# MoE combine moved into the expert loop: zero-filled result rows, a separate row block for the last expert, and re-laid-out result tiles

A Trainium2 kernel in raw Bass, reviewed for correctness before it was run.

## The reference

~~~python
import jax
import jax.numpy as jnp
from jax import lax
import numpy as np
D_MODEL = 1024
BATCH = 1
SEQ = 512
DEPTH = 1
CHUNK = 64
N_META = 16
PAD_FRONT = (-N_META) % CHUNK
CONV_DIM = D_MODEL
CONV_WIDTH = 31
M_HEADS = 4
M_DV = D_MODEL // M_HEADS
M_DK = M_DV // 2
M_DIM = M_HEADS * M_DV
QK_SCALE = M_DK ** -0.5
N_EXPERTS = 32
TOP_K = 4
D_FF = D_MODEL
SWIGLU_ALPHA = 1.702
SWIGLU_LIMIT = 7.0
MOE_BLOCK = 128
NORM_EPS = 1e-5
NEG_GATE = -1.0e4
GLU_OFF = 0
Q_OFF = GLU_OFF + 2 * CONV_DIM
K_OFF = Q_OFF + M_HEADS * M_DK
V_OFF = K_OFF + M_HEADS * M_DK
I_OFF = V_OFF + M_DIM
F_OFF = I_OFF + M_HEADS
O_OFF = F_OFF + M_HEADS
GC_OFF = O_OFF + M_DIM
GM_OFF = GC_OFF + D_MODEL
N_IN = GM_OFF + D_MODEL
kernel_name = 'hybrid_conformer_mlstm_moe_block'
def rms_norm(x, g):
    xf = x.astype(jnp.float32)
    y = xf * lax.rsqrt(jnp.mean(xf * xf, axis=-1, keepdims=True) + NORM_EPS)
    return (y * g.astype(jnp.float32)).astype(x.dtype)
def layer_norm(x, g, b):
    xf = x.astype(jnp.float32)
    mu = jnp.mean(xf, axis=-1, keepdims=True)
    var = jnp.mean(jnp.square(xf - mu), axis=-1, keepdims=True)
    y = (xf - mu) * lax.rsqrt(var + NORM_EPS)
    return (y * g.astype(jnp.float32) + b.astype(jnp.float32)).astype(x.dtype)
def conformer_conv(zc, dw_w, dw_b, ln_g, ln_b, pw_w, pw_b):
    a, gate = jnp.split(zc, 2, axis=-1)
    y = a * jax.nn.sigmoid(gate)
    y = lax.conv_general_dilated(
        y, dw_w[:, None, :].astype(y.dtype), window_strides=(1,),
        padding=[(CONV_WIDTH - 1, 0)], dimension_numbers=('NWC', 'WIO', 'NWC'),
        feature_group_count=CONV_DIM) + dw_b
    y = jax.nn.silu(layer_norm(y, ln_g, ln_b))
    return y @ pw_w + pw_b
def mlstm_chunkwise(q, k, v, ig, lf):
    bsz, nh, length, dk = q.shape
    dv = v.shape[-1]
    nc = length // CHUNK
    q = q.reshape(bsz, nh, nc, CHUNK, dk)
    k = k.reshape(bsz, nh, nc, CHUNK, dk)
    v = v.reshape(bsz, nh, nc, CHUNK, dv)
    ig = ig.reshape(bsz, nh, nc, CHUNK)
    b = jnp.cumsum(lf.reshape(bsz, nh, nc, CHUNK), axis=-1)
    g = b[..., -1]
    a = g[..., None] - b + ig
    m_loc = jnp.max(a, axis=-1)
    w = jnp.exp(a - m_loc[..., None])
    c_loc = jnp.einsum('bhcs,bhcsv,bhcsk->bhcvk', w, v, k)
    n_loc = jnp.einsum('bhcs,bhcsk->bhck', w, k)
    def step(carry, inp):
        c_st, n_st, m_st = carry
        c_l, n_l, m_l, g_c = inp
        m_new = jnp.maximum(g_c + m_st, m_l)
        s_old = jnp.exp(g_c + m_st - m_new)
        s_loc = jnp.exp(m_l - m_new)
        c_new = s_old[..., None, None] * c_st + s_loc[..., None, None] * c_l
        n_new = s_old[..., None] * n_st + s_loc[..., None] * n_l
        return (c_new, n_new, m_new), (c_st, n_st, m_st)
    init = (jnp.zeros((bsz, nh, dv, dk), jnp.float32),
            jnp.zeros((bsz, nh, dk), jnp.float32),
            jnp.zeros((bsz, nh), jnp.float32))
    xs = (jnp.moveaxis(c_loc, 2, 0), jnp.moveaxis(n_loc, 2, 0),
          jnp.moveaxis(m_loc, 2, 0), jnp.moveaxis(g, 2, 0))
    _, (c_prev, n_prev, m_prev) = lax.scan(step, init, xs)
    c_prev = jnp.moveaxis(c_prev, 0, 2)
    n_prev = jnp.moveaxis(n_prev, 0, 2)
    m_prev = jnp.moveaxis(m_prev, 0, 2)
    causal = jnp.tril(jnp.ones((CHUNK, CHUNK), dtype=bool))
    d_log = jnp.where(causal, b[..., :, None] - b[..., None, :] + ig[..., None, :], -jnp.inf)
    inter_log = b + m_prev[..., None]
    m_t = jnp.maximum(inter_log, jnp.max(d_log, axis=-1))
    s = jnp.einsum('bhctk,bhcsk->bhcts', q, k) * jnp.exp(d_log - m_t[..., None])
    inter_sc = jnp.exp(inter_log - m_t)
    num = (jnp.einsum('bhcts,bhcsv->bhctv', s, v)
           + inter_sc[..., None] * jnp.einsum('bhctk,bhcvk->bhctv', q, c_prev))
    den = jnp.sum(s, axis=-1) + inter_sc * jnp.einsum('bhctk,bhck->bhct', q, n_prev)
    h = num / jnp.maximum(jnp.abs(den), jnp.exp(-m_t))[..., None]
    return h.reshape(bsz, nh, length, dv)
def mlstm_branch(z, norm_g, out_w):
    bsz, length, _ = z.shape
    def to_heads(cols, dh):
        return cols.reshape(bsz, length, M_HEADS, dh).transpose(0, 2, 1, 3).astype(jnp.float32)
    q = to_heads(z[..., Q_OFF:K_OFF], M_DK) * QK_SCALE
    k = to_heads(z[..., K_OFF:V_OFF], M_DK)
    v = to_heads(z[..., V_OFF:I_OFF], M_DV)
    ig = z[..., I_OFF:F_OFF].astype(jnp.float32).transpose(0, 2, 1)
    lf = jax.nn.log_sigmoid(z[..., F_OFF:O_OFF].astype(jnp.float32)).transpose(0, 2, 1)
    pad4 = ((0, 0), (0, 0), (PAD_FRONT, 0), (0, 0))
    pad3 = pad4[:3]
    h = mlstm_chunkwise(jnp.pad(q, pad4), jnp.pad(k, pad4), jnp.pad(v, pad4),
                        jnp.pad(ig, pad3, constant_values=NEG_GATE), jnp.pad(lf, pad3))
    h = h[:, :, PAD_FRONT:].transpose(0, 2, 1, 3)
    h = h * lax.rsqrt(jnp.mean(h * h, axis=-1, keepdims=True) + NORM_EPS)
    h = h.reshape(bsz, length, M_DIM) * norm_g.astype(jnp.float32)
    o = jax.nn.sigmoid(z[..., O_OFF:GC_OFF])
    return (o * h.astype(z.dtype)) @ out_w
def moe_ffn(xt, router_w, router_b, w1, b1, w2, b2):
    n_tok, d = xt.shape
    logits = xt.astype(jnp.float32) @ router_w.astype(jnp.float32) + router_b.astype(jnp.float32)
    top_val, top_idx = lax.top_k(logits, TOP_K)
    gates = jax.nn.softmax(top_val, axis=-1).astype(xt.dtype)
    n_asg = n_tok * TOP_K
    flat_e = top_idx.reshape(-1)
    order = jnp.argsort(flat_e)
    sorted_e = flat_e[order]
    counts = jnp.bincount(flat_e, length=N_EXPERTS)
    padded = (counts + MOE_BLOCK - 1) // MOE_BLOCK * MOE_BLOCK
    grp_start = jnp.cumsum(counts) - counts
    pad_end = jnp.cumsum(padded)
    pad_start = pad_end - padded
    dest_sorted = (pad_start[sorted_e] + jnp.arange(n_asg) - grp_start[sorted_e]).astype(jnp.int32)
    n_blocks = -(-n_asg // MOE_BLOCK) + N_EXPERTS
    slot_tok = jnp.full((n_blocks * MOE_BLOCK,), n_tok, jnp.int32).at[dest_sorted].set(
        (order // TOP_K).astype(jnp.int32))
    blk_e = jnp.minimum(jnp.searchsorted(pad_end, jnp.arange(n_blocks) * MOE_BLOCK, side='right'),
                        N_EXPERTS - 1)
    x_ext = jnp.concatenate([xt, jnp.zeros((1, d), xt.dtype)], axis=0)
    xs = x_ext[slot_tok].reshape(n_blocks, MOE_BLOCK, d)
    def expert_block(args):
        xb, e = args
        hcat = xb @ w1[e] + b1[e]
        h_glu, h_lin = jnp.split(hcat, 2, axis=-1)
        h_glu = jnp.minimum(h_glu, SWIGLU_LIMIT)
        h_lin = jnp.clip(h_lin, -SWIGLU_LIMIT, SWIGLU_LIMIT)
        act = h_glu * jax.nn.sigmoid(SWIGLU_ALPHA * h_glu) * (h_lin + 1.0)
        return act @ w2[e] + b2[e]
    ys = lax.map(expert_block, (xs, blk_e)).reshape(n_blocks * MOE_BLOCK, d)
    dest = jnp.zeros((n_asg,), jnp.int32).at[order].set(dest_sorted).reshape(n_tok, TOP_K)
    return jnp.einsum('nk,nkd->nd', gates, ys[dest])
def setup_inputs(seed: int = 0) -> dict:
    key = jax.random.key(seed)
    ks = jax.random.split(key, 24)
    D = D_MODEL
    nrm = jax.random.normal
    b_in = 0.02 * nrm(ks[4], (DEPTH, N_IN), jnp.float32)
    b_in = b_in.at[:, F_OFF:O_OFF].add(jnp.linspace(3.0, 6.0, M_HEADS))
    return {
        'x': nrm(ks[0], (BATCH, SEQ, D), jnp.float32),
        'meta_tokens': nrm(ks[1], (N_META, D), jnp.float32),
        'norm_mix_g': 1.0 + 0.02 * nrm(ks[2], (DEPTH, D), jnp.float32),
        'w_in': nrm(ks[3], (DEPTH, D, N_IN), jnp.float32) * D ** -0.5,
        'b_in': b_in,
        'conv_dw_w': nrm(ks[5], (DEPTH, CONV_WIDTH, CONV_DIM), jnp.float32) * CONV_WIDTH ** -0.5,
        'conv_dw_b': 0.02 * nrm(ks[6], (DEPTH, CONV_DIM), jnp.float32),
        'conv_ln_g': 1.0 + 0.02 * nrm(ks[7], (DEPTH, CONV_DIM), jnp.float32),
        'conv_ln_b': 0.02 * nrm(ks[8], (DEPTH, CONV_DIM), jnp.float32),
        'conv_pw_w': nrm(ks[9], (DEPTH, CONV_DIM, D), jnp.float32) * CONV_DIM ** -0.5,
        'conv_pw_b': 0.02 * nrm(ks[10], (DEPTH, D), jnp.float32),
        'mlstm_norm_g': 1.0 + 0.02 * nrm(ks[11], (DEPTH, M_DIM), jnp.float32),
        'mlstm_out_w': nrm(ks[12], (DEPTH, M_DIM, D), jnp.float32) * M_DIM ** -0.5,
        'w_out': nrm(ks[13], (DEPTH, D, D), jnp.float32) * D ** -0.5,
        'norm_ffn_g': 1.0 + 0.02 * nrm(ks[14], (DEPTH, D), jnp.float32),
        'router_w': nrm(ks[15], (DEPTH, D, N_EXPERTS), jnp.float32) * D ** -0.5,
        'router_b': 0.01 * nrm(ks[16], (DEPTH, N_EXPERTS), jnp.float32),
        'expert_w1': nrm(ks[17], (DEPTH, N_EXPERTS, D, 2 * D_FF), jnp.float32) * D ** -0.5,
        'expert_b1': 0.02 * nrm(ks[18], (DEPTH, N_EXPERTS, 2 * D_FF), jnp.float32),
        'expert_w2': nrm(ks[19], (DEPTH, N_EXPERTS, D_FF, D), jnp.float32) * D_FF ** -0.5,
        'expert_b2': 0.02 * nrm(ks[20], (DEPTH, N_EXPERTS, D), jnp.float32),
        'final_norm_g': 1.0 + 0.02 * nrm(ks[21], (D,), jnp.float32),
    }
def reference(x, meta_tokens, norm_mix_g, w_in, b_in, conv_dw_w, conv_dw_b, conv_ln_g, conv_ln_b,
              conv_pw_w, conv_pw_b, mlstm_norm_g, mlstm_out_w, w_out, norm_ffn_g, router_w, router_b,
              expert_w1, expert_b1, expert_w2, expert_b2, final_norm_g):
    bsz, seq, d = x.shape
    meta = jnp.broadcast_to(meta_tokens.astype(x.dtype)[None], (bsz, N_META, d))
    h = jnp.concatenate([meta, x], axis=1)
    for l in range(DEPTH):
        u = rms_norm(h, norm_mix_g[l])
        z = u @ w_in[l] + b_in[l]
        conv_out = conformer_conv(z[..., GLU_OFF:Q_OFF], conv_dw_w[l], conv_dw_b[l], conv_ln_g[l],
                                  conv_ln_b[l], conv_pw_w[l], conv_pw_b[l])
        mlstm_out = mlstm_branch(z, mlstm_norm_g[l], mlstm_out_w[l])
        g_conv = jax.nn.sigmoid(z[..., GC_OFF:GM_OFF])
        g_mlstm = jax.nn.sigmoid(z[..., GM_OFF:N_IN])
        h = h + (g_conv * conv_out + g_mlstm * mlstm_out) @ w_out[l]
        u2 = rms_norm(h, norm_ffn_g[l])
        h = h + moe_ffn(u2.reshape(-1, d), router_w[l], router_b[l], expert_w1[l], expert_b1[l],
                        expert_w2[l], expert_b2[l]).reshape(h.shape)
    return rms_norm(h, final_norm_g)[:, N_META:]
_drawn_inputs = setup_inputs
def setup_inputs(seed=0):
    import zlib
    import numpy as np
    out = dict(_drawn_inputs(seed))
    spreads = {}
    factors = {'expert_b1': 5.495, 'expert_b2': 6.268, 'final_norm_g': 2.746}
    for name, (base, spread) in spreads.items():
        noise = np.random.default_rng([zlib.crc32(name.encode()), seed]).standard_normal(out[name].shape)
        drawn = base * np.exp(spread * noise) if base else spread * noise
        out[name] = jnp.asarray(drawn.astype(out[name].dtype))
    for name, factor in factors.items():
        out[name] = (out[name] * factor).astype(out[name].dtype)
    return out
~~~

## The kernel before

This version passed the check below.

Parts that the change does not touch are left out, as marked.

~~~python
import concourse.bass as bass
from concourse import mybir
from contextlib import ExitStack
import numpy as np
F32 = mybir.dt.float32
F32R = mybir.dt.float32r
BF16 = mybir.dt.bfloat16
I32 = mybir.dt.int32
U32 = mybir.dt.uint32
ACT = mybir.ActivationFunctionType
ALU = mybir.AluOpType
AX = mybir.AxisListType
P = 128
D = 1024
SEQ = 512
META = 16
NT = META + SEQ
HALF = NT // 2
KT = D // P
TT = SEQ // P
HEADS = 4
DV = D // HEADS
DK = DV // 2
VW = DV + 1
CHUNKS = TT + 1
CONV_W = 31
CONV_STEPS = CONV_W + 1
TAPS_GLU, TAPS_QK, TAPS_BEFORE_V, TAPS_BETWEEN_V = 6, 58, 16, 3
PADL = CONV_W - 1 - META
CIN = PADL + NT
QK_SCALE = DK ** -0.5
EPS = 1e-5
NE = 32
TOPK = 4
DFF = D
ALPHA = 1.702
LIMIT = 7.0
GRP = 256
GT = GRP // P
MASKED = 1.0e30
GATE_OFF = D
Q_OFF = 2 * D
K_OFF = Q_OFF + HEADS * DK
V_OFF = K_OFF + HEADS * DK
I_OFF = V_OFF + D
F_OFF = I_OFF + HEADS
O_OFF = F_OFF + HEADS
GC_OFF = O_OFF + D
GM_OFF = GC_OFF + D
F_ROW = 32
W_ROW, FLOOR_ROW = 32, 64
ROWS = 96
GLU_PAIR, QK_PAIR, V_PAIR, SIG_PAIR, PW_PAIR, OW_PAIR, WO_PAIR = 0, 4, 6, 8, 14, 16, 18
B_A, B_Q, B_SIG, LN_G, LN_B, PW_B, MN_G, DW_B = 0, 16, 24, 48, 56, 64, 72, 80
VEC_ROWS = 88
N_VECS = 12
SLOTS = 96
TG = SLOTS // 32
CG = 4
PASSES = -(-SEQ // SLOTS)
PARTS = 3
NONE = 1 << 14
RING = 12
W1C = KT
LATE = 3
RC = DFF * 2
SILU_TILES = ((0, 1, 2), (3, 4), (5, 6, 7), ())
PW_BANKS = (2, 3, 6, 7)
OW_BANKS = ((0, 1, 4, 5), (2, 3, 0, 1))
V_BANKS = (4, 5, 0, 1, 2)
GATES_AFTER = 4
def chunk_span(c):
    return (0, META) if c == 0 else (META + P * (c - 1), META + P * c)
def hybrid_block(nc, x, meta_tokens, norm_mix_g, w_in, b_in, conv_dw_w, conv_dw_b, conv_ln_g, conv_ln_b,
# ... lines 75 to 77 left out
    with ctx:
        def sem(name):
            return ctx.enter_context(nc.semaphore(name))
# ... lines 81 to 83 left out
        def at(name, shape, dt, offset):
            return nc.alloc_sbuf_tensor_at(name, shape, dt, offset=offset).ap()
        def size(shape, dt=F32):
            return -(-int(np.prod(shape[1:])) * mybir.dt.size(dt) // 32) * 32
        def take(name, shape, dt=F32):
            off = top[0]
            top[0] += size(shape, dt)
# ... lines 91 to 138 left out
        EVEN, ODD = 6, 7
# ... lines 140 to 153 left out
        GC, OG, GM = 0, KT, 2 * KT
# ... lines 155 to 181 left out
            ffn_at[0] += size(shape, dt)
            return at(name, shape, dt, off)
        u2 = in_stage("u2", [P, TT, D])
        assert ffn_at[0] <= stage_at + 2 * size([P, KT, GRP])
        last_g = at("last_g", [P, D], F32, ffn_at[0])
        one_hot = in_stage("one_hot", [P, TT, TOPK, NE])
        picked = in_stage("picked", [P, TT, TOPK, NE])
        mask = in_stage("mask", [P, TT, NE], BF16)
        place = in_stage("place", [P, TT, TOPK])
        dest = in_stage("dest", [P, TT * TOPK], I32)
        code = in_stage("code", [P, TT * TOPK], I32)
        expert_id = in_stage("expert_id", [P, NE])
        earlier = in_stage("earlier", [P, P], BF16)
        all_ones = in_stage("all_ones", [P, P], BF16)
        steps96 = in_stage("steps96", [P, PASSES - 1])
        no_code = in_stage("no_code", [SLOTS, PASSES * NE], I32)
        group_of = in_stage("group_of", [P, 1])
        token_of = in_stage("token_of", [SLOTS, PASSES * NE + 2], I32)
        row_of = in_stage("row_of", [P, TG, PASSES * NE + 1], I32)
# ... lines 201 to 211 left out
        y_out = in_stage("y_out", [P, TG, GRP])
        bias1 = in_stage("bias1", [P, 2, GRP])
        bias2 = in_stage("bias2", [P, GRP])
        u2T = in_stage("u2T", [P, 2, KT, P])
        bias_rest = in_stage("bias_rest", [PARTS * NE, 3 * D])
        bias_parts = in_stage("bias_parts", [PARTS * NE, 3 * D], BF16)
        expert_row = in_stage("expert_row", [PARTS * NE, NE + 1], BF16)
        row_pick = in_stage("row_pick", [PARTS * NE, 32], BF16)
        assert ffn_at[0] <= gates_at + chan
        y_in = at("y_in", [P, TT, TOPK, D], F32, ring_end - TT * TOPK * size([P, D]))
        u2_dram = nc.dram_tensor("u2_rows", [SEQ, D], F32).ap()
        y_dram = nc.dram_tensor("y_rows", [SEQ * TOPK * CG, GRP], F32).ap()
        table = nc.dram_tensor("slot_table", [PASSES * SLOTS * NE, 1], I32).ap()
        square_sum = small[:, 0:5]
        row_rstd = small[:, 5:10]
        minus_half = small[:, 10:11]
        if_bias = small[:, 11:12]
        m_prev = small[0:HEADS, 12:17]
        minus_m_end = small[0:HEADS, 17:22]
        den_inv = small[:, 22:26]
        head_square = small[:, 26:30]
# ... lines 233 to 240 left out
        banks = ctx.enter_context(nc.psum_tensor("banks", [P, 8, 512], F32)).ap()
# ... lines 242 to 270 left out
        moe_consts, mask_made, dest_made, table_set, table_written = sem("moe_consts"), sem("mask_made"), sem("dest_made"), sem("table_set"), sem("table_written")
        table_in, tables_made, passes_made, shifted, gate_exp = sem("table_in"), sem("tables_made"), sem("passes_made"), sem("shifted"), sem("gate_exp")
        ring_in = [sem(f"ring_in{c}") for c in range(RING)]
        ring_used = [sem(f"ring_used{c}") for c in range(RING)]
        xs_in, xs_used, xT_made, idx_step = sem("xs_in"), sem("xs_used"), sem("xT_made"), sem("idx_step")
        in_slot_made, rows_mm = sem("in_slot_made"), sem("rows_mm")
        hid_mm, glu_made, sig_made, actT_made = sem("hid_mm"), sem("glu_made"), sem("sig_made"), sem("actT_made")
        y_mm, y_made, y_stored, ffn_step = sem("y_mm"), sem("y_made"), sem("y_stored"), sem("ffn_step")
        bias_split, rows_in = sem("bias_split"), sem("rows_in")
        bias_in, bias_mm, bias_made = sem("bias_in"), sem("bias_mm"), sem("bias_made")
        y_loaded = [sem(f"y_loaded{i}") for i in range(TT + 1)]
        last_g_in, summed, out_made = sem("last_g_in"), sem("summed"), sem("out_made")
        PAIR_TICKS = 8
        def pair_tick(n, k):
            return n * PAIR_TICKS + (PAIR_TICKS + k)
        def w_source(stage_pair, s, j):
            m, a0, b0, step = {
                QK_PAIR: (w_in[0], Q_OFF, K_OFF, GRP),
                V_PAIR: (w_in[0], V_OFF, V_OFF + GRP, 2 * GRP),
# ... lines 290 to 298 left out
        SIG_OFFS = (GC_OFF, O_OFF, GM_OFF)
        IDX = 3 + TG
        ORDER = [TT] + list(range(TT))
        PARTS_OF_U = [(TT, 0)] + [(i, h) for i in range(TT) for h in range(2)]
# ... lines 303 to 305 left out
        def _(sp):
# ... lines 307 to 331 left out
            with nc.allow_non_contiguous_dma(reason="8 biases"):
                for r, off in ((0, I_OFF), (F_ROW, F_OFF)):
                    sp.dma_start(if_bias[r:r + HEADS], b2[off:off + HEADS].rearrange("(r c) -> r c", c=1)).then_inc(vecs_in, 16)
            sp.dma_start(vb_bc, b_in[:, V_OFF:V_OFF + D].to_broadcast([P, D])).then_inc(vb_in, 16)
            with sp.Fori(1, 4) as j:
                load_glu(j)
# ... lines 338 to 354 left out
            sp.wait_ge(h_lo_made, 2 * TT)
            sp.dma_start(h_res, x[0].rearrange("(i p) d -> p i d", p=P)).then_inc(res_in, 16)
            for c in range(4):
                load_chunk(0, c)
# ... lines 359 to 367 left out
            sp.dma_start(w_router, router_w[0].rearrange("(k p) e -> p k e", p=P)).then_inc(router_in, 16)
            sp.dma_start(rb_bc, router_b.to_broadcast([P, NE])).then_inc(router_in, 16)
            sp.dma_start(gf_bc, norm_ffn_g.to_broadcast([P, D])).then_inc(gf_in, 16)
            for i in range(TT):
                sp.wait_ge(u2_made, i + 1)
# ... lines 373 to 377 left out
            for m in range(PARTS):
                sp.dma_start(bias_rest[NE * m:NE * (m + 1), 0:2 * D], expert_b1[0]).then_inc(bias_in, 16)
                sp.dma_start(bias_rest[NE * m:NE * (m + 1), 2 * D:3 * D], expert_b2[0]).then_inc(bias_in, 16)
            sp.wait_ge(table_written, 16 * TT * TOPK)
            by_slot = table.rearrange("(q i e) o -> i q (e o)", i=SLOTS, e=NE)
            sp.dma_start(token_of[:, 0:PASSES * NE].rearrange("i (q e) -> i q e", e=NE), by_slot).then_inc(table_in, 16)
            for g in range(CG):
                for t in range(TG):
                    sp.dma_start(row_of[32 * g:32 * (g + 1), t, 0:PASSES * NE].rearrange("i (q e) -> i q e", e=NE),
                                 by_slot[32 * t:32 * (t + 1)]).then_inc(rows_in, 16)
            sp.dma_start(last_g, final_norm_g.rearrange("(a d) -> a d", a=1).to_broadcast([P, D])).then_inc(last_g_in, 16)
            def load_block(n, e):
                for c in range(RING):
                    if c in (W1C - 1, RING - 1):
                        sp.wait_ge(hid_mm if c < W1C else y_mm, n * TG)
                    else:
                        sp.wait_ge(ring_used[c], n)
                    load_chunk(e, c)
            with sp.Fori(1, NE) as e:
                load_block(e, e)
            sp.wait_ge(passes_made, 1)
            passes = sp.value_load(n_passes[0:1, 0:1], min_val=1, max_val=PASSES)
            with sp.If(passes > 1):
                with sp.Fori(1, passes) as q:
                    with sp.Fori(0, NE) as e:
                        load_block(q * NE + e, e)
            sp.wait_ge(y_stored, passes * (16 * TG * NE))
            results = y_dram.rearrange("(i p r) n -> i p (r n)", i=TT, p=P)
            for n, (i, a, b) in enumerate([(i, 0, TOPK) for i in range(TT - 1)] + [(TT - 1, 0, 2), (TT - 1, 2, TOPK)]):
                sp.dma_start(y_in[:, i, a:b], results[i].rearrange("p (k d) -> p k d", k=TOPK)[:, a:b]).then_inc(y_loaded[n], 16)
            for i in range(TT):
                sp.wait_ge(out_made, i + 1)
                sp.dma_start(out[0, P * i:P * (i + 1), :], h_res[:, i]).then_inc(stored, 16)
            sp.wait_ge(stored, 16 * TT)
        @block.gpsimd
        def _(pool):
            steps = [0]
            def chain(ins):
                steps[0] += 1
                ins.then_inc(pool_step, 1)
                pool.wait_ge(pool_step, steps[0])
            pool.sem_inc(head_out, 1)
# ... lines 420 to 422 left out
            nc.gpsimd.memset(ident, 0.0)
            chain(nc.gpsimd.memset(maskpos, 0.0))
            nc.gpsimd.affine_select(out=ident, in_=ident, compare_op=ALU.not_equal, fill=1.0, base=0,
                                    pattern=[[-1, P]], channel_multiplier=1).then_inc(consts_made, 1)
            nc.gpsimd.affine_select(out=maskpos, in_=maskpos, compare_op=ALU.is_ge, fill=MASKED, base=0,
                                    pattern=[[1, P]], channel_multiplier=-1).then_inc(consts_made, 1)
            nc.gpsimd.memset(mean_w, 1.0 / D).then_inc(consts_made, 1)
            nc.gpsimd.memset(conv_in[:, :, 0:PADL], 0.0).then_inc(consts_made, 1)
            nc.gpsimd.memset(gate_rows, 0.0).then_inc(consts_made, 1)
            nc.gpsimd.memset(keep_row, 1.0).then_inc(consts_made, 1)
            pool.wait_ge(ifw_zeroed, 1)
            with nc.allow_non_contiguous_dma(reason="4 columns of each row"):
                for off, col in ((I_OFF, 0), (F_OFF, F_ROW)):
                    pool.dma_start(wif[:, :, col:col + HEADS],
                                   w_in[0].rearrange("(k p) n -> p k n", p=P)[:, :, off:off + HEADS]).then_inc(ifw_in, 16)
            def rstd(rows, sums, to, n, done=None):
                chain(nc.gpsimd.tensor_scalar(to, sums, 1.0 / n, EPS, ALU.mult, ALU.add))
                ins = nc.gpsimd.tensor_tensor(to, to, minus_half[0:rows].to_broadcast([rows, to.shape[1]]), ALU.pow)
                if done is None:
                    chain(ins)
                else:
                    ins.then_inc(done, 1)
            for n, i in enumerate(ORDER):
                rows = P if i < TT else META
                pool.wait_ge(squared, n + 1)
                rstd(rows, square_sum[0:rows, i:i + 1], row_rstd[0:rows, i:i + 1], D, rstd_made)
            for s in range(2):
# ... lines 450 to 461 left out
            pool.wait_ge(var_made, 1)
            nc.gpsimd.tensor_tensor(ln_rstd, ln_rstd, minus_half.to_broadcast([P, TT]), ALU.pow).then_inc(rstd_bc_made, 1)
            split_pair(PW_PAIR - 1)
            for t in range(KT):
                pool.wait_ge(sig_out, OG + t + 1)
                og = gates[:, OG + t]
                nc.gpsimd.tensor_scalar(og, og, vec[:, MN_G + t:MN_G + t + 1], None, ALU.mult).then_inc(og_made, 1)
            split_pair(PW_PAIR)
            for i in range(TT):
                pool.wait_ge(h_squared, HEADS * (i + 1))
                rstd(P, head_square, head_rstd, DV)
                nc.gpsimd.tensor_tensor(head_scale, head_rstd, den_inv, ALU.mult).then_inc(h_scaled, 1)
            with pool.Fori(PW_PAIR + 1, WO_PAIR + 2) as n:
                split_pair(n)
            def ffn_norm(i):
                pool.wait_ge(squared, CHUNKS + i + 1)
                rstd(P, h_square[:, i:i + 1], h_rstd[:, i:i + 1], D, rstd_made)
            ffn_norm(0)
# ... lines 480 to 504 left out
            for m in range(TT * TOPK):
                pool.wait_ge(dest_made, m // TOPK + 1)
                pool.indirect_dma_start(out=table, out_offset=bass.IndirectOffsetOnAxis(ap=dest[:, m:m + 1], axis=0),
                                        in_=code[:, m:m + 1], in_offset=None).then_inc(table_written, 16)
            pool.wait_ge(tables_made, 1)
            for i in range(TT):
                pool.wait_ge(u2_stored[i], 16)
            def gather(n, copied):
                nc.gpsimd.tensor_copy(token_now, token_of[:, bass.ds(n, 1)]).then_inc(idx_step, 1)
                pool.wait_ge(idx_step, copied)
                carry_wait(0)
                pool.indirect_dma_start(out=xs, out_offset=None, in_=u2_dram,
                                        in_offset=bass.IndirectOffsetOnAxis(ap=token_now, axis=0),
                                        bounds_check=last_token, oob_is_err=False).then_inc(xs_in, 16)
            def carry_wait(i):
                nc.gpsimd.tensor_tensor(carrier[:, 1 + i:2 + i], carrier[:, 0:1], carrier[:, 0:1], ALU.add).then_inc(idx_step, 1)
            last_token = pool.to_reg(SEQ - 1)
            last_row = pool.to_reg(SEQ * TOPK * CG - 1)
            gather(1, 1)
            pool.wait_ge(tables_made, 2)
            passes = pool.value_load(n_passes[0:1, 0:1], min_val=1, max_val=PASSES)
            with pool.Fori(0, passes) as q:
                with pool.Fori(0, NE) as e:
                    n = q * NE + e
                    nc.gpsimd.tensor_copy(row_now, row_of[:, :, bass.ds(n, 1)].rearrange("p t o -> p (t o)")).then_inc(idx_step, 1)
                    pool.wait_ge(xs_used, n + 2)
                    gather(n + 2, n * IDX + 4)
                    for t in range(TG):
                        pool.wait_ge(y_made, n * TG + (t + 2))
                        carry_wait(1 + t)
                        pool.indirect_dma_start(out=y_dram, out_offset=bass.IndirectOffsetOnAxis(ap=row_now[:, t:t + 1], axis=0),
                                                in_=y_out[:, t], in_offset=None, bounds_check=last_row,
                                                oob_is_err=False).then_inc(y_stored, 16)
                    pool.wait_ge(y_stored, (n + 1) * (16 * TG))
            for i in range(TT):
                pool.wait_ge(squared, CHUNKS + TT + i + 1)
                rstd(P, f_square[:, i:i + 1], f_rstd[:, i:i + 1], D, rstd_made)
        X_BANKS = (3, 0)
# ... lines 543 to 550 left out
        def _(act):
            steps = [0]
            def chain(ins):
                steps[0] += 1
                ins.then_inc(act_step, 1)
                act.wait_ge(act_step, steps[0])
            act.dma_start(g_bc, norm_mix_g.to_broadcast([P, D])).then_inc(g_in, 16)
            def split_hi(n, s):
                act.wait_ge(w_in_sem[s], w_loads(n))
                act.wait_ge(mm_done, pair_tick(n, 8 if s else 2) - PAIR_TICKS)
                nc.scalar.activation(w_hi[:, s], stage[:, s], ACT.Copy).then_inc(w_hi_made[s], 1)
            for m, i in enumerate(ORDER):
# ... lines 563 to 565 left out
                if m:
                    act.wait_ge(squared, m)
                nc.scalar.activation(square_out[0:n], src, ACT.Square, accum_out=square_sum[0:n, i:i + 1]).then_inc(squared, 1)
            for j, (i, h) in enumerate(PARTS_OF_U):
                if j == 4:
# ... lines 571 to 599 left out
                act.wait_ge(m_rows, 1)
                for c in range(CHUNKS):
                    a, b = chunk_span(c)
                    nc.scalar.activation(gate_rows[W_ROW:W_ROW + HEADS, a:b], gate_rows[0:HEADS, a:b], ACT.Exp,
                                         bias=minus_m_end[:, c:c + 1]).then_inc(gate_rows_made, 1)
                    if c:
                        nc.scalar.activation(inter_row[:, a:b], m_row[:, a:b], ACT.Exp, scale=-1.0,
                                             bias=m_prev[:, c:c + 1]).then_inc(gate_rows_made, 1)
                nc.scalar.activation(gate_rows[FLOOR_ROW:FLOOR_ROW + HEADS], b_row, ACT.Exp, scale=-1.0).then_inc(gate_rows_made, 1)
            for ct in range(KT):
                n, s = ct // 2, ct % 2
                for h in range(2):
                    unit = 2 * ct + h
                    act.wait_ge(mm_done, pair_tick(n, (5 + 3 * h) if s else 1 + h))
                    if unit >= 2:
                        act.wait_ge(glu_out, unit - 1)
                    nc.scalar.activation(sg[:, h], banks[:, 2 * slot_of(unit) + 1, 0:HALF], ACT.Sigmoid,
                                         bias=vec[:, KT + ct:KT + ct + 1]).then_inc(glu_sig, 1)
                    if unit == GATES_AFTER - 1:
                        gate_inputs()
                    elif unit == GATES_AFTER:
                        forget_logs()
                split_hi(n + 1, s)
                if ct == GATES_AFTER:
                    gate_weights()
            for j in range(2):
                n = QK_PAIR + j
                for c in range(GT):
                    act.wait_ge(mm_done, pair_tick(n, 1 + c))
                    hd = 2 * j + c
                    nc.scalar.activation(q_sb[:, hd], banks[:, 4 + c], ACT.Identity, bias=q_bias[:, hd:hd + 1],
                                         scale=QK_SCALE).then_inc(qk_out, 1)
                split_hi(n + 1, 0)
                for c in range(GT):
                    act.wait_ge(mm_done, pair_tick(n, 5 + 3 * c))
# ... lines 635 to 660 left out
            act.wait_ge(conv_step, CONV_STEPS * KT)
            nc.scalar.activation(squares, conv, ACT.Square).then_inc(squares_made, 1)
            with act.Fori(2, 4) as j:
                sigmoid_pair(j)
# ... lines 665 to 692 left out
            for i in range(TT):
# ... lines 694 to 696 left out
                for h in range(HEADS):
                    nc.scalar.activation(banks[:, 4 + h, 0:DV], h_buf[i % 2][:, h], ACT.Square, scale=den_inv[:, h:h + 1],
                                         accum_out=head_square[:, h:h + 1]).then_inc(h_squared, 1)
                act.wait_ge(h_scaled, i + 1)
                act.wait_ge(h_squared, HEADS * (i + 1))
# ... lines 702 to 722 left out
            for i in range(TT):
                act.wait_ge(wo_out, TT + i + 1)
                nc.scalar.activation(u2[:, i], h_res[:, i], ACT.Square, accum_out=h_square[:, i:i + 1]).then_inc(squared, 1)
                if i:
                    u2T_part(act, i - 1)
# ... lines 728 to 730 left out
            act.wait_ge(shifted, 1)
            nc.scalar.activation(gate_w, gate_w, ACT.Exp).then_inc(gate_exp, 1)
            act.wait_ge(mm_done, pair_tick(WO_PAIR + 1, 8))
            for m in range(2):
# ... lines 735 to 742 left out
            def pick_rows(e):
                nc.scalar.activation(row_pick, expert_row[:, bass.ds(e, 1)].to_broadcast([PARTS * NE, 32]), ACT.Copy).then_inc(bias_made, 1)
            act.wait_ge(moe_consts, 3)
            pick_rows(0)
# ... lines 747 to 757 left out
                        act.wait_ge(glu_made, n * TG + (t + 1))
                        nc.scalar.activation(sig[:, t], hid[:, t, 0:GRP], ACT.Sigmoid, scale=ALPHA).then_inc(sig_made, 1)
                    for t in range(TG):
                        sigmoid(t)
                    act.wait_ge(xs_used, n + 2)
                    for m in range(2):
                        nc.scalar.activation(xT[:, 4 * m:4 * m + 4], banks[:, m, 0:4 * SLOTS].rearrange("p (k s) -> p k s", s=SLOTS),
                                             ACT.Copy).then_inc(xT_made, 1)
            for i in range(TT):
                act.wait_ge(summed, i + 1)
                nc.scalar.activation(y_in[:, i, 0], h_res[:, i], ACT.Square, accum_out=f_square[:, i:i + 1]).then_inc(squared, 1)
        @block.tensor
        def _(pe):
            def product(dst, stationary, moving, k):
                a, b = stationary
                c, d = moving
                for n, (l, r) in enumerate(((a, c), (b, c), (a, d))):
                    last = nc.tensor.matmul(dst, l, r, start=(k == 0 and n == 0), stop=(k == KT - 1 and n == 2))
                return last
            def weights(s, k, c):
                return w_hi[:, s, k, P * c:P * (c + 1)], w_lo[:, s, k, P * c:P * (c + 1)]
            def channel_tile(s, c, src, dst, span, ticks=None):
                hi, lo = src
                for k in range(KT):
# ... lines 782 to 786 left out
            main = slice(META, NT)
            pe.wait_ge(consts_made, 1)
            for j, (i, h) in enumerate(PARTS_OF_U):
                pe.wait_ge(scaled, (j + 1) // 2 + 1)
# ... lines 791 to 819 left out
            for ct in range(KT):
                s = ct % 2
                wait_weights(ct // 2, s)
                for h in range(2):
                    unit = 2 * ct + h
# ... lines 825 to 834 left out
            for j in range(2):
                for s in range(2):
                    wait_weights(QK_PAIR + j, s)
                    for c in range(GT):
# ... lines 839 to 844 left out
                        else:
# ... lines 846 to 849 left out
                            for h in range(2):
                                channel_tile(1, c, u, banks[:, 2 * c + h, 0:HALF], halves[h], 3 if h else None)
            def token_tile(s, src, dst, span, ticks=None):
                hi, lo = src
                for k in range(KT):
# ... lines 855 to 1144 left out
        def _(dve):
# ... lines 1146 to 1229 left out
            def take_v(j):
                if j == 0:
                    dve.wait_ge(vb_in, 16)
                for i in range(TT + 1):
                    dve.wait_ge(mm_done, pair_tick(V_PAIR + j, 3 + i + (i == TT)))
                    n, dst = (P, v_sb[:, i]) if i < TT else (META, v_meta)
                    nc.vector.tensor_tensor(dst[:, 2 * j:2 * j + 2, 0:DV], banks[0:n, V_BANKS[i]].rearrange("p (h v) -> p h v", v=DV),
                                            vb_bc[0:n, 512 * j:512 * (j + 1)].rearrange("p (h v) -> p h v", v=DV),
                                            ALU.add).then_inc(v_out, 1)
                    conv_on(TAPS_BETWEEN_V)
            chain(nc.vector.memset(v_sb[:, :, :, DV:VW], 1.0))
# ... lines 1241 to 1245 left out
            def head_probs(h):
# ... lines 1247 to 1254 left out
                dve.wait_ge(d_made, h + 1)
                nc.vector.tensor_tensor(probs[:, one], probs[:, one], banks[:, 3:4], ALU.mult).then_inc(head_out, 1)
            dve.wait_ge(cols_made, 1)
            head_probs(0)
            dve.wait_ge(conv_step, CONV_STEPS * KT)
            nc.vector.tensor_reduce(channel_sum, conv.rearrange("p k t -> p t k"), axis=AX.X, op=ALU.add).then_inc(summed_up, 1)
            head_probs(1)
            dve.wait_ge(ln_mm, 1)
            nc.vector.tensor_tensor(conv, conv, banks[:, 0:1].to_broadcast([P, KT, SEQ]), ALU.subtract).then_inc(centered, 1)
            dve.wait_ge(squares_made, 1)
            nc.vector.tensor_reduce(square_total, squares.rearrange("p k t -> p t k"), axis=AX.X, op=ALU.add).then_inc(summed_up, 1)
            with dve.Fori(2, 4) as h:
                head_probs(h)
            dve.wait_ge(ln_mm, 2)
            nc.vector.tensor_scalar(ln_rstd, banks[:, 0, 0:TT], EPS, None, ALU.add).then_inc(var_made, 1)
            dve.wait_ge(ln_mm, 3)
            for k in range(KT):
                nc.vector.tensor_tensor(conv[:, k], conv[:, k], banks[:, 0], ALU.mult).then_inc(normed, 1)
            def update_state(c):
                for h in range(HEADS):
# ... lines 1275 to 1278 left out
                    else:
                        dve.wait_ge(h_mm, HEADS * (c - 1) + h + 1)
                        nc.vector.scalar_tensor_tensor(out=state[:, h], in0=state[:, h], scalar=decay[:, h, c - 1:c], in1=src,
                                                       op0=ALU.mult, op1=ALU.add).then_inc(state_out, 1)
            def gated(i):
                dve.wait_ge(og_made, KT)
                for f in range(2):
                    dve.wait_ge(ht_mm, 2 * i + f + 1)
                    og = gates[:, OG + 4 * f:OG + 4 * f + 4, P * i:P * (i + 1)]
                    nc.vector.tensor_tensor(og, og, banks[:, f].rearrange("p (d t) -> p d t", t=P), ALU.mult).then_inc(ht_gated, 1)
            def split_rest(i):
                for f in range(2):
# ... lines 1291 to 1324 left out
            for j in range(2):
                for t in range(4):
                    dve.wait_ge(mm_done, pair_tick(PW_PAIR + j, (1 + t) if t < 2 else 3 * t - 1))
                    g = gates[:, GC + 4 * j + t]
                    nc.vector.scalar_tensor_tensor(out=g, in0=banks[:, PW_BANKS[t]], scalar=vec[:, PW_B + 4 * j + t:PW_B + 4 * j + t + 1],
                                                   in1=g, op0=ALU.add, op1=ALU.mult).then_inc(pw_out, 1)
            for j in range(2):
                for t in range(4):
                    n = 4 * j + t
                    dve.wait_ge(mm_done, pair_tick(OW_PAIR + j, (1 + t) if t < 2 else 3 * t - 1))
                    g, m = gates[:, GC + n], gates[:, GM + n]
                    nc.vector.tensor_tensor(m, m, banks[:, OW_BANKS[j][t]], ALU.mult).then_inc(ow_out, 1)
                    dve.wait_ge(ow_out, n + 1)
                    nc.vector.tensor_tensor(g, g, m, ALU.add).then_inc(mixed, 1)
                    dve.wait_ge(mix_hi_made, n + 1)
                    nc.vector.tensor_tensor(mix_lo[:, n], g, mix_hi[:, n].bitcast(F32), ALU.subtract).then_inc(mix_lo_made, 1)
            dve.wait_ge(res_in, 16)
            for j in range(2):
                for i in range(TT):
                    dve.wait_ge(mm_done, pair_tick(WO_PAIR + j, 3 + i if i < TT - 1 else 8))
                    r = h_res[:, i, 512 * j:512 * (j + 1)]
                    nc.vector.tensor_tensor(r, r, banks[:, 4 * (1 - j) + i], ALU.add).then_inc(wo_out, 1)
            dve.wait_ge(gf_in, 16)
            for i in range(TT):
                dve.wait_ge(rstd_made, CHUNKS + i + 1)
                nc.vector.scalar_tensor_tensor(out=u2[:, i], in0=h_res[:, i], scalar=h_rstd[:, i:i + 1], in1=gf_bc,
                                               op0=ALU.mult, op1=ALU.mult).then_inc(u2_made, 1)
            dve.wait_ge(router_in, 32)
            dve.wait_ge(moe_consts, 2)
            def choose(i):
# ... lines 1355 to 1361 left out
                with nc.allow_low_precision(reason="ones and zeros"):
                    nc.vector.tensor_reduce(mask[:, i], one_hot[:, i].rearrange("p k e -> p e k"), axis=AX.X, op=ALU.add).then_inc(mask_made, 1)
            def find_slots(i):
                dve.wait_ge(place_mm, i + 1)
                nc.vector.scalar_tensor_tensor(out=in_slot[:, i], in0=slot_no, scalar=banks[:, 2, 0:1],
                                               in1=mask[:, i, 0:1].to_broadcast([P, SLOTS]), op0=ALU.is_equal,
                                               op1=ALU.mult).then_inc(in_slot_made, 1)
                chain(nc.vector.tensor_tensor(picked[:, i], one_hot[:, i], banks[:, 2, 0:NE].unsqueeze(1).to_broadcast([P, TOPK, NE]),
                                              ALU.mult))
                chain(nc.vector.tensor_reduce(place[:, i], picked[:, i], axis=AX.X, op=ALU.add))
                nc.vector.scalar_tensor_tensor(out=dest[:, TOPK * i:TOPK * (i + 1)], in0=place[:, i], scalar=float(NE), in1=expert_f[:, i],
                                               op0=ALU.mult, op1=ALU.add).then_inc(dest_made, 1)
            for i in range(TT):
                choose(i)
                if i:
                    find_slots(i - 1)
            find_slots(TT - 1)
            nc.vector.tensor_tensor(gate_w, best[:, :, 0:TOPK], best[:, :, 0:1].to_broadcast([P, TT, TOPK]), ALU.subtract).then_inc(shifted, 1)
            dve.wait_ge(bias_split, 1)
            nc.vector.tensor_tensor(bias_rest, bias_rest, bias_parts, ALU.subtract).then_inc(bias_split, 1)
# ... lines 1382 to 1384 left out
            chain(nc.vector.tensor_reduce(count_max, over[:, 0:PASSES - 1], axis=AX.X, op=ALU.add))
            nc.vector.tensor_scalar(n_passes, count_max, 1.0, None, ALU.add).then_inc(passes_made, 1)
            dve.wait_ge(gate_exp, 1)
            chain(nc.vector.tensor_reduce(gate_sum, gate_w, axis=AX.X, op=ALU.add))
            chain(nc.vector.reciprocal(gate_sum, gate_sum))
            chain(nc.vector.tensor_tensor(gate_w, gate_w, gate_sum.unsqueeze(2).to_broadcast([P, TT, TOPK]), ALU.mult))
            dve.wait_ge(bias_split, 3)
            nc.vector.tensor_tensor(bias_rest[last_part], bias_rest[last_part], bias_parts[last_part], ALU.subtract).then_inc(bias_split, 1)
            dve.wait_ge(table_in, 16)
            nc.vector.tensor_scalar(token_of, token_of, 2, None, ALU.arith_shift_right).then_inc(tables_made, 1)
            dve.wait_ge(rows_in, 16 * CG * TG)
            nc.vector.tensor_scalar(row_of, row_of, float(CG), group_of, ALU.mult, ALU.add).then_inc(tables_made, 1)
            passes = dve.value_load(n_passes[0:1, 0:1], min_val=1, max_val=PASSES)
            STEPS = 4 * TG
            with dve.Fori(0, passes) as q:
                with dve.Fori(0, NE) as e:
                    n = q * NE + e
                    k = [0]
                    def own(ins):
                        k[0] += 1
                        ins.then_inc(ffn_step, 1)
                        dve.wait_ge(ffn_step, n * STEPS + k[0])
                    def clamped(t):
                        dve.wait_ge(hid_mm, n * TG + (t + 1))
                        own(nc.vector.tensor_tensor(hid[:, t], banks[:, t], bias1.rearrange("p h n -> p (h n)"), ALU.add))
                        nc.vector.tensor_scalar(hid[:, t, 0:GRP], hid[:, t, 0:GRP], LIMIT, None, ALU.min).then_inc(glu_made, 1)
                        own(nc.vector.tensor_scalar(hid[:, t, GRP:2 * GRP], hid[:, t, GRP:2 * GRP], LIMIT, -LIMIT, ALU.min, ALU.max))
                    def activated(t):
# ... lines 1413 to 1421 left out
                    for t in range(TG):
                        clamped(t)
                        activated(t)
                    assert k[0] == STEPS
                    dve.wait_ge(bias_made, n * 3 + 3)
                    dve.wait_ge(idx_step, n * IDX + 3)
                    for t in range(TG):
                        dve.wait_ge(y_mm, n * TG + (t + 1))
                        nc.vector.tensor_tensor(y_out[:, t], banks[:, 3 + t, 0:GRP], bias2, ALU.add).then_inc(y_made, 1)
            for i in range(TT):
                dve.wait_ge(y_loaded[i], 16)
                for j in range(TOPK):
                    if i == TT - 1 and j == 2:
                        dve.wait_ge(y_loaded[TT], 16)
                    ins = nc.vector.scalar_tensor_tensor(out=h_res[:, i], in0=y_in[:, i, j], scalar=gate_w[:, i, j:j + 1], in1=h_res[:, i],
                                                         op0=ALU.mult, op1=ALU.add)
                    if j < TOPK - 1:
                        chain(ins)
                    else:
                        ins.then_inc(summed, 1)
                if i:
                    scale_out(dve, i - 1)
            scale_out(dve, TT - 1)
_INS = ['x', 'meta_tokens', 'norm_mix_g', 'w_in', 'b_in', 'conv_dw_w', 'conv_dw_b', 'conv_ln_g', 'conv_ln_b',
        'conv_pw_w', 'conv_pw_b', 'mlstm_norm_g', 'mlstm_out_w', 'w_out', 'norm_ffn_g', 'router_w', 'router_b',
        'expert_w1', 'expert_b1', 'expert_w2', 'expert_b2', 'final_norm_g']
_OUTS = [((1, SEQ, D), 'float32')]
def kernel(**inputs):
    import numpy as _np
    import concourse.bacc as _bacc
    from concourse import mybir as _mybir
# ... lines 1453 to 1455 left out
    for name in _INS:
        a = _np.ascontiguousarray(inputs[name])
        arrays[f"in_{name}_dram"] = a
        args.append(nc.dram_tensor(f"in_{name}_dram", a.shape, _mybir.dt.from_np(a.dtype), kind="ExternalInput").ap())
    for i, (shape, dtype) in enumerate(_OUTS):
        dt = _mybir.dt.from_np(_np.dtype(dtype))
        args.append(nc.dram_tensor(f"out_{i}_dram", shape, dt, kind="ExternalOutput").ap())
# ... lines 1463 to 1466 left out
~~~

## The change

The weighted sum of the expert outputs used to start only after the last expert had stored its rows. This version loads each token's TOPK rows while the last expert of a pass is still computing, and adds the first of them between that expert's output tiles. The last expert stores into its own block of rows, which is added at the end with `gate_last`. `y_rows` is zeroed early from the Activation queue so that missing rows contribute nothing, and `gate_now` is nonzero only in the final pass.

~~~diff
--- before.py
+++ after.py
@@ -187,8 +187,12 @@
         one_hot = in_stage("one_hot", [P, TT, TOPK, NE])
         picked = in_stage("picked", [P, TT, TOPK, NE])
         mask = in_stage("mask", [P, TT, NE], BF16)
         place = in_stage("place", [P, TT, TOPK])
+        passes_left = in_stage("passes_left", [P, TT * TOPK])
+        gate_now = in_stage("gate_now", [P, TT, TOPK])
+        gate_pick = in_stage("gate_pick", [P, TT, TOPK])
+        gate_last = in_stage("gate_last", [P, TT])
         dest = in_stage("dest", [P, TT * TOPK], I32)
         code = in_stage("code", [P, TT * TOPK], I32)
         expert_id = in_stage("expert_id", [P, NE])
         earlier = in_stage("earlier", [P, P], BF16)
@@ -217,11 +221,17 @@
         bias_parts = in_stage("bias_parts", [PARTS * NE, 3 * D], BF16)
         expert_row = in_stage("expert_row", [PARTS * NE, NE + 1], BF16)
         row_pick = in_stage("row_pick", [PARTS * NE, 32], BF16)
         assert ffn_at[0] <= gates_at + chan
-        y_in = at("y_in", [P, TT, TOPK, D], F32, ring_end - TT * TOPK * size([P, D]))
+        tile_size = TOPK * size([P, D])
+        y_in = [at(f"y_in{i}", [P, TOPK, D], F32, stage_at if i == TT - 1 else ring_end - tile_size * (TT - 1 - i)) for i in range(TT)]
+        y_last = at("y_last", [P, TT, D], F32, ring_end - tile_size * TT)
+        empty_row, _ = take("empty_row", [P, GRP])
+        assert top[0] <= limit, (top[0], limit)
+        Y_ROWS = SEQ * TOPK * CG
+        EMPTIED = (Y_ROWS + SEQ * CG) // (P * KT)
         u2_dram = nc.dram_tensor("u2_rows", [SEQ, D], F32).ap()
-        y_dram = nc.dram_tensor("y_rows", [SEQ * TOPK * CG, GRP], F32).ap()
+        y_dram = nc.dram_tensor("y_rows", [Y_ROWS + SEQ * CG, GRP], F32).ap()
         table = nc.dram_tensor("slot_table", [PASSES * SLOTS * NE, 1], I32).ap()
         square_sum = small[:, 0:5]
         row_rstd = small[:, 5:10]
         minus_half = small[:, 10:11]
@@ -276,8 +286,9 @@
         in_slot_made, rows_mm = sem("in_slot_made"), sem("rows_mm")
         hid_mm, glu_made, sig_made, actT_made = sem("hid_mm"), sem("glu_made"), sem("sig_made"), sem("actT_made")
         y_mm, y_made, y_stored, ffn_step = sem("y_mm"), sem("y_made"), sem("y_stored"), sem("ffn_step")
         bias_split, rows_in = sem("bias_split"), sem("rows_in")
+        y_emptied, sum_step = sem("y_emptied"), sem("sum_step")
         bias_in, bias_mm, bias_made = sem("bias_in"), sem("bias_mm"), sem("bias_made")
         y_loaded = [sem(f"y_loaded{i}") for i in range(TT + 1)]
         last_g_in, summed, out_made = sem("last_g_in"), sem("summed"), sem("out_made")
         PAIR_TICKS = 8
@@ -392,20 +403,32 @@
                         sp.wait_ge(hid_mm if c < W1C else y_mm, n * TG)
                     else:
                         sp.wait_ge(ring_used[c], n)
                     load_chunk(e, c)
+            results = y_dram[0:Y_ROWS].rearrange("(i p r) n -> i p (r n)", i=TT, p=P)
+            def load_results(q):
+                n = q * NE + (NE - 1)
+                sp.wait_ge(y_stored, n * (16 * TG))
+                for i in reversed(range(TT)):
+                    if i < TT - 1:
+                        for c in range(2 * (TT - 2 - i), 2 * (TT - 2 - i) + 2):
+                            sp.wait_ge(ring_used[c], n + 1)
+                    sp.dma_start(y_in[i], results[i].rearrange("p (k d) -> p k d", k=TOPK)).then_inc(y_loaded[i], 16)
             with sp.Fori(1, NE) as e:
                 load_block(e, e)
+            load_results(0)
             sp.wait_ge(passes_made, 1)
             passes = sp.value_load(n_passes[0:1, 0:1], min_val=1, max_val=PASSES)
             with sp.If(passes > 1):
                 with sp.Fori(1, passes) as q:
                     with sp.Fori(0, NE) as e:
+                        sp.wait_ge(summed, q * TT)
                         load_block(q * NE + e, e)
+                    load_results(q)
             sp.wait_ge(y_stored, passes * (16 * TG * NE))
-            results = y_dram.rearrange("(i p r) n -> i p (r n)", i=TT, p=P)
-            for n, (i, a, b) in enumerate([(i, 0, TOPK) for i in range(TT - 1)] + [(TT - 1, 0, 2), (TT - 1, 2, TOPK)]):
-                sp.dma_start(y_in[:, i, a:b], results[i].rearrange("p (k d) -> p k d", k=TOPK)[:, a:b]).then_inc(y_loaded[n], 16)
+            last_rows = y_dram[Y_ROWS:Y_ROWS + SEQ * CG].rearrange("(i p r) n -> i p (r n)", i=TT, p=P)
+            for i in range(TT):
+                sp.dma_start(y_last[:, i], last_rows[i]).then_inc(y_loaded[TT], 16)
             for i in range(TT):
                 sp.wait_ge(out_made, i + 1)
                 sp.dma_start(out[0, P * i:P * (i + 1), :], h_res[:, i]).then_inc(stored, 16)
             sp.wait_ge(stored, 16 * TT)
@@ -428,8 +451,9 @@
                                     pattern=[[1, P]], channel_multiplier=-1).then_inc(consts_made, 1)
             nc.gpsimd.memset(mean_w, 1.0 / D).then_inc(consts_made, 1)
             nc.gpsimd.memset(conv_in[:, :, 0:PADL], 0.0).then_inc(consts_made, 1)
             nc.gpsimd.memset(gate_rows, 0.0).then_inc(consts_made, 1)
+            nc.gpsimd.memset(empty_row, 0.0).then_inc(consts_made, 1)
             nc.gpsimd.memset(keep_row, 1.0).then_inc(consts_made, 1)
             pool.wait_ge(ifw_zeroed, 1)
             with nc.allow_non_contiguous_dma(reason="4 columns of each row"):
                 for off, col in ((I_OFF, 0), (F_OFF, F_ROW)):
@@ -518,9 +542,10 @@
                                         bounds_check=last_token, oob_is_err=False).then_inc(xs_in, 16)
             def carry_wait(i):
                 nc.gpsimd.tensor_tensor(carrier[:, 1 + i:2 + i], carrier[:, 0:1], carrier[:, 0:1], ALU.add).then_inc(idx_step, 1)
             last_token = pool.to_reg(SEQ - 1)
-            last_row = pool.to_reg(SEQ * TOPK * CG - 1)
+            last_row = pool.to_reg(Y_ROWS + SEQ * CG - 1)
+            pool.wait_ge(y_emptied, 16 * KT)
             gather(1, 1)
             pool.wait_ge(tables_made, 2)
             passes = pool.value_load(n_passes[0:1, 0:1], min_val=1, max_val=PASSES)
             with pool.Fori(0, passes) as q:
@@ -605,8 +630,9 @@
                     if c:
                         nc.scalar.activation(inter_row[:, a:b], m_row[:, a:b], ACT.Exp, scale=-1.0,
                                              bias=m_prev[:, c:c + 1]).then_inc(gate_rows_made, 1)
                 nc.scalar.activation(gate_rows[FLOOR_ROW:FLOOR_ROW + HEADS], b_row, ACT.Exp, scale=-1.0).then_inc(gate_rows_made, 1)
+            y_parts = y_dram.rearrange("(p a) c -> p a c", p=P)
             for ct in range(KT):
                 n, s = ct // 2, ct % 2
                 for h in range(2):
                     unit = 2 * ct + h
@@ -621,8 +647,12 @@
                         forget_logs()
                 split_hi(n + 1, s)
                 if ct == GATES_AFTER:
                     gate_weights()
+                if ct == 0:
+                    act.wait_ge(consts_made, 7)
+                act.dma_start(y_parts[:, EMPTIED * ct:EMPTIED * (ct + 1)],
+                              empty_row.unsqueeze(1).to_broadcast([P, EMPTIED, GRP])).then_inc(y_emptied, 16)
             for j in range(2):
                 n = QK_PAIR + j
                 for c in range(GT):
                     act.wait_ge(mm_done, pair_tick(n, 1 + c))
@@ -763,10 +793,10 @@
                     for m in range(2):
                         nc.scalar.activation(xT[:, 4 * m:4 * m + 4], banks[:, m, 0:4 * SLOTS].rearrange("p (k s) -> p k s", s=SLOTS),
                                              ACT.Copy).then_inc(xT_made, 1)
             for i in range(TT):
-                act.wait_ge(summed, i + 1)
-                nc.scalar.activation(y_in[:, i, 0], h_res[:, i], ACT.Square, accum_out=f_square[:, i:i + 1]).then_inc(squared, 1)
+                act.wait_ge(summed, passes * TT + (i + 1))
+                nc.scalar.activation(y_in[i][:, 0], h_res[:, i], ACT.Square, accum_out=f_square[:, i:i + 1]).then_inc(squared, 1)
         @block.tensor
         def _(pe):
             def product(dst, stationary, moving, k):
                 a, b = stationary
@@ -1392,14 +1422,21 @@
             nc.vector.tensor_tensor(bias_rest[last_part], bias_rest[last_part], bias_parts[last_part], ALU.subtract).then_inc(bias_split, 1)
             dve.wait_ge(table_in, 16)
             nc.vector.tensor_scalar(token_of, token_of, 2, None, ALU.arith_shift_right).then_inc(tables_made, 1)
             dve.wait_ge(rows_in, 16 * CG * TG)
+            for t in range(TG):
+                rows = row_of[:, t, 0:PASSES * NE].rearrange("p (q e) -> p q e", e=NE)[:, :, NE - 1]
+                chain(nc.vector.tensor_scalar(rows, rows, 2, None, ALU.arith_shift_right))
+                chain(nc.vector.tensor_scalar(rows, rows, float(Y_ROWS // CG), None, ALU.add))
             nc.vector.tensor_scalar(row_of, row_of, float(CG), group_of, ALU.mult, ALU.add).then_inc(tables_made, 1)
+            nc.vector.tensor_copy(passes_left, count_max.to_broadcast([P, TT * TOPK]))
+            chain(nc.vector.scalar_tensor_tensor(out=gate_pick, in0=expert_f, scalar=float(NE - 1), in1=gate_w, op0=ALU.is_equal, op1=ALU.mult))
+            chain(nc.vector.tensor_reduce(gate_last, gate_pick, axis=AX.X, op=ALU.add))
             passes = dve.value_load(n_passes[0:1, 0:1], min_val=1, max_val=PASSES)
             STEPS = 4 * TG
+            SUMS = 2 + TT * (TOPK - 1)
             with dve.Fori(0, passes) as q:
-                with dve.Fori(0, NE) as e:
-                    n = q * NE + e
+                def expert(n, between=None):
                     k = [0]
                     def own(ins):
                         k[0] += 1
                         ins.then_inc(ffn_step, 1)
@@ -1427,21 +1464,39 @@
                     dve.wait_ge(idx_step, n * IDX + 3)
                     for t in range(TG):
                         dve.wait_ge(y_mm, n * TG + (t + 1))
                         nc.vector.tensor_tensor(y_out[:, t], banks[:, 3 + t, 0:GRP], bias2, ALU.add).then_inc(y_made, 1)
-            for i in range(TT):
-                dve.wait_ge(y_loaded[i], 16)
-                for j in range(TOPK):
-                    if i == TT - 1 and j == 2:
-                        dve.wait_ge(y_loaded[TT], 16)
-                    ins = nc.vector.scalar_tensor_tensor(out=h_res[:, i], in0=y_in[:, i, j], scalar=gate_w[:, i, j:j + 1], in1=h_res[:, i],
-                                                         op0=ALU.mult, op1=ALU.add)
-                    if j < TOPK - 1:
-                        chain(ins)
+                        if between:
+                            between(t)
+                with dve.Fori(0, NE - 1) as e:
+                    expert(q * NE + e)
+                nc.vector.scalar_tensor_tensor(out=gate_now.rearrange("p i k -> p (i k)"), in0=passes_left, scalar=0.0,
+                                               in1=gate_w.rearrange("p i k -> p (i k)"), op0=ALU.is_equal, op1=ALU.mult).then_inc(sum_step, 1)
+                dve.wait_ge(sum_step, q * SUMS + 1)
+                nc.vector.tensor_scalar(passes_left, passes_left, -1.0, None, ALU.add).then_inc(sum_step, 1)
+                dve.wait_ge(sum_step, q * SUMS + 2)
+                def combine(m):
+                    i, j = TT - 1 - m // TOPK, m % TOPK
+                    if j == 0:
+                        dve.wait_ge(y_loaded[i], q * 16 + 16)
                     else:
-                        ins.then_inc(summed, 1)
-                if i:
-                    scale_out(dve, i - 1)
+                        dve.wait_ge(sum_step, q * SUMS + ((TOPK - 1) * (m // TOPK) + (2 + j)))
+                    nc.vector.scalar_tensor_tensor(out=h_res[:, i], in0=y_in[i][:, j], scalar=gate_now[:, i, j:j + 1], in1=h_res[:, i],
+                                                   op0=ALU.mult, op1=ALU.add).then_inc(summed if j == TOPK - 1 else sum_step, 1)
+                def between(t):
+                    if t < TG - 1:
+                        for m in range(3 * t, 3 * t + 3):
+                            combine(m)
+                expert(q * NE + (NE - 1), between)
+                for m in range(3 * (TG - 1), TT * TOPK):
+                    combine(m)
+            dve.wait_ge(summed, passes * TT)
+            dve.wait_ge(y_loaded[TT], 16 * TT)
+            for i in range(TT):
+                nc.vector.scalar_tensor_tensor(out=h_res[:, i], in0=y_last[:, i], scalar=gate_last[:, i:i + 1], in1=h_res[:, i],
+                                               op0=ALU.mult, op1=ALU.add).then_inc(summed, 1)
+            for i in range(TT - 1):
+                scale_out(dve, i)
             scale_out(dve, TT - 1)
 _INS = ['x', 'meta_tokens', 'norm_mix_g', 'w_in', 'b_in', 'conv_dw_w', 'conv_dw_b', 'conv_ln_g', 'conv_ln_b',
         'conv_pw_w', 'conv_pw_b', 'mlstm_norm_g', 'mlstm_out_w', 'w_out', 'norm_ffn_g', 'router_w', 'router_b',
         'expert_w1', 'expert_b1', 'expert_w2', 'expert_b2', 'final_norm_g']
~~~

## The check

The check is the build for the chip, then a run in the instruction-level simulator with its race detector on. The run must end, and the outputs must be finite and agree with the reference within bounds. The ways it can end:

A. it passes
B. a data race: two accesses to the same memory (SBUF, PSUM or DRAM) that nothing orders, a PSUM bank conflict among them
C. a semaphore race: a wait that different increments can meet, or an increment or clear that is not ordered with a wait and can change what the wait sees
D. deadlock or hang: instructions wait on each other for ever, whether the build finds the cycle, the simulator stops, or the run times out
E. NaN or inf turns up in an output or on the way
F. wrong values: finite, but they differ from the reference by more than the check allows
G. a read of memory that was never written or still holds another tile's data, or an access out of bounds
H. the build refuses the kernel: no space, an operand or instruction that the hardware rules do not allow, or a check of the builder such as low-precision accumulation
I. the chip stops the program with an error

## The review, before the run

**Row numbers.** `Y_ROWS` is 8192 and the tensor has 10240 rows. `EMPTIED` is 10, and 8 DMAs of 10 rows per partition cover all 80.
- For expert 31, code becomes `(token + 2048)*4 + g`, which is at most 10239 and equals `last_row`.
- An empty slot holds 16384. It becomes 24576 for expert 31 and 65536 for the others, so the bounds check drops both.
- The shift and add on `rows` are chained before the multiply over `row_of`.

**Zero fill.** `empty_row` is the sixth `consts_made` increment and act waits for 7. Pool waits `y_emptied, 16 * KT` before any store. SP's reads inherit that order through `y_stored`.

Inserting this memset moves `keep_row` from the sixth increment to the seventh. A left-out wait for 6 would no longer cover it by itself. The row apparently serves the gate scans, which follow `rstd_made`. Pool raises `rstd_made` after that memset, so order should still hold.

**DRAM overlap.** `load_results` waits `y_stored, n * (16 * TG)` with n = 32q + 31. Pool drains each expert's stores before starting the next, so this count means experts up to 30 are done. Expert 31 writes only rows from 8192 up, while SP reads `y_dram[0:Y_ROWS]`. This is disjoint if the detector uses the real scatter addresses. The earlier scatters into `table`, left in flight together, suggest that it does.

**SBUF reuse.** `y_in[3]` sits at `stage_at`, over u2 (16384 bytes each).
- u2's DMA readers finish before Pool's first store, because Pool waits `u2_stored`.
- PE's readers precede its later matmuls.

`y_in[2]`, `y_in[1]` and `y_in[0]` lie 16, 32 and 48 KiB below `ring_end`. Their loads wait for chunks 0–1, 2–3 and 4–5 at `n + 1`. This is right only if chunk 0 is the highest slot. The ring allocation is not shown, but address formula and wait formula agree on it. This place deserves the least trust: with a forward layout, the load of `y_in[2]` would overwrite w2 under expert 31's matmuls.

`y_last` is loaded only after every store, so all weight reads are over.

**Next pass.** Loads wait `summed, q * TT`, and each pass adds exactly TT. Stores of pass q+1 follow DVE's combine of pass q in program order, so the reads are not overtaken.

**Counts.** `SUMS` = 2 + 12 = 14. For tile a and step j the wait is 2 + 3a + j, exactly the previous step's increment. The fourth step raises `summed` instead. Act waits `passes * TT + (i + 1)`, matching the final loop. `y_loaded[i]` gains 16 per pass, and `y_loaded[TT]` reaches 64 before its wait.

**Deadlock.** In expert 31, `combine(0)` needs only stores through expert 30. `combine(4)`, between y tiles 1 and 2, needs `ring_used[0]` and `ring_used[1]` from hidden-layer matmuls that DVE has already consumed. Nothing there needs expert 31's later stores.

**Numerics.** `passes_left` equals `count_max` minus q, so gates apply in the last pass only. Earlier passes add zero times finite data. Expert 31's ordinary rows remain zero, and its real row is added once with `gate_last`. This needs `count_max` equal on every partition. `steps96` spans P and `all_ones` is P by P, which fits.

**Same-engine order.** The unchained `passes_left` copy is followed by a chained instruction. `gate_pick`, `gate_last` and `gate_now` are each waited for.

**Space.** The stage grows by 224 bytes and `empty_row` by 1024, both under asserts whose slack is not visible. `last_g` still covers only `one_hot` and `picked` (4096 bytes).

Chances: A 68%, B 12%, C 2%, D 4%, E 1%, F 4%, G 2%, H 6%, I 1%.

Forecast: A

## The result

The version passed the check. It also gave the right result on a Trainium2 chip.

## Why

The version passed the check and gave the right result on the chip. No earlier try and no run with a part left out is shown, so each reason below rests on the code together with that pass. The broken variants named here were not run.

**Reading rows while expert 31 still stores.** `load_results` waits `y_stored, n * (16 * TG)`. In pass 0, n is 31, so the count is 31 × 48 = 1488.
- Pool ends every expert with `pool.wait_ge(y_stored, (n + 1) * (16 * TG))`, so its three scatters are complete before the next expert's begin. The count 1488 therefore means experts 0 to 30 have landed.
- Expert 31's scatters may be in flight during the read, but they go only to rows 8192 to 10239, while `results` covers `y_dram[0:Y_ROWS]`, rows 0 to 8191.
- The shift by 2, the add of `Y_ROWS // CG` = 2048 and the later multiply by 4 give 8192 + 4·token + g. Without the add, these rows would fall among those being read.

**No cycle.** On DVE, `combine(0)` comes after y tile 0 and before y tiles 1 and 2. It needs stores only through expert 30. If SP had waited for (n + 1) × 48 instead, SP would need y tiles that DVE makes only after `combine(0)`, and both would stop. `combine(4)` needs chunks 0 and 1 released by expert 31's hidden products, and DVE has already waited for all of those.

**Reused SBUF.** `y_in[3]` lies over u2. Pool waits for every `u2_stored` before its first gather, and SP's load follows 1488 counts of stores. Tiles 2, 1 and 0 lie 16, 32 and 48 KiB below `ring_end`, and their loads wait on chunks 0–1, 2–3 and 4–5 at `n + 1`. At 8 KiB a chunk, this matches a ring whose first chunk is highest. In the opposite layout, tile 2 would fall on w2 chunks that expert 31 is still reading. `y_last` is loaded only after all stores.

**Finite values.** Rows 0 to 8191 receive no store for expert 31's assignments, and in early passes other rows can also be without a store. In the simulator, which fills unwritten memory with NaN, these rows would without a fill hold NaN. The eight fills cover 8 × 10 rows on each of 128 partitions, which is all 10240. Act waits for all seven `consts_made` increments printed first, and Pool waits `y_emptied, 16 * KT` = 128 before storing.

**Shared DMA semaphores.** The skill page on DMA bandwidth and descriptors says that only the full count proves data landed. `y_emptied` (8 DMAs, 128) and `y_loaded[TT]` (4 DMAs, 64) are each waited for at the total of everything issued. Pool waits for `y_stored` (3 scatters, 48 per expert) at the total issued so far before it issues more, so expert 31's increments cannot help to meet SP's wait for 1488. Each other `y_loaded[i]` carries one DMA per pass.

**Sums.** `SUMS` is 14: 2 for the gate steps and 12 for the first three additions of four tiles. Within a pass, step j of tile a, for j from 1 to 3, waits 2 + 3a + j, exactly the previous addition; step 0 waits for the tile's load. The next pass's first addition to a tile is ordered through SP, which waits `summed, q * TT` before reloading.

**Gates.** `gate_now` is nonzero only when `passes_left` is zero, so each ordinary row counts once. Expert 31's row counts once through `gate_last`.

**Not settled.** Whether any run needed more than one pass is not shown, so the reload path rests on the code alone. Whether the race detector knows the scatters' real rows, or treats indirect stores more loosely, is also unknown.

## On a chip

A simulator pass alone leaves open whether the overlapping stores and loads, and the chained additions on one engine, behave under real timing; the DMA and VectorE skill pages say that neither queue order nor engine order by itself makes written data visible to the DMA or instruction that follows directly. The code waits on semaphores at those places, and the chip result reported was right. For an input that needs several passes, nothing shown answers the question.

## The review in hindsight

The forecast of A was right. The step that decided it was the row arithmetic joined with the store count: "this count means experts up to 30 are done", while expert 31 writes "only rows from 8192 up". That separates expert 31's stores from the reads of `y_rows` that may run beside them.

The second deciding step was the ring. The review saw that the address formula and the wait formula agree on a reversed layout, named this as the least trusted place, and said what the other layout would break. The pass fits the reversed layout.

The deadlock check was sound. It could also have noted that SP must get through the last `load_block` before `load_results`; those waits ask only for progress through expert 30, so nothing is held. The review checked several passes by counting, which no run shown is known to confirm.

## What to carry to other kernels

When a load is moved ahead of the end of its producer loop, write out which rows the awaited count proves and which rows may still be in flight, and check that the read covers only the first kind. Check too that the waiting instruction does not stand, in its engine's order, before work that the awaited count needs. Where several DMAs share a semaphore, check that increments of a later DMA cannot help to meet a wait meant for earlier ones: wait for the total of all that may have been issued, or issue no more until that total is reached. If a sum reads rows that may never be stored, fill them, with the fill ordered before the stores and the reads, because a zero weight does not remove a NaN.
